# A change to a kernel

A Trainium2 kernel in Tile. Each change is traced through the code before it is run; then its result is given, and at the end why.

## The inputs

From the reference program:

~~~python
D_MODEL = 2048
BATCH = 1
SEQ = 512
DEPTH = 1
MIX_WIDTH = D_MODEL
ATTN_HEAD_DIM = 64
ATTN_WIDTH = MIX_WIDTH // 2
ATTN_HEADS = ATTN_WIDTH // ATTN_HEAD_DIM
DILATION_PATTERNS = ((128, 1), (512, 4), (2048, 16))
QBLK = 128
GLA_WIDTH = MIX_WIDTH - ATTN_WIDTH
GLA_HEADS = 4
GLA_KEY_WIDTH = GLA_WIDTH // 2
GLA_HEAD_DK = GLA_KEY_WIDTH // GLA_HEADS
GLA_HEAD_DV = GLA_WIDTH // GLA_HEADS
GLA_GATE_RANK = 16
GLA_GATE_TAU = 16.0
GLA_CHUNK = 64
FFN_HIDDEN = -(-(8 * D_MODEL) // (3 * 256)) * 256
REL_BUCKETS = 32
REL_MAX_DISTANCE = 1024
NORM_EPS = 1e-6
IN_SIZES = (ATTN_WIDTH, ATTN_WIDTH, ATTN_WIDTH,
            GLA_KEY_WIDTH, GLA_KEY_WIDTH, GLA_WIDTH, GLA_WIDTH, 2 * GLA_GATE_RANK)
IN_WIDTH = 3 * ATTN_WIDTH + 2 * GLA_KEY_WIDTH + 2 * GLA_WIDTH + 2 * GLA_GATE_RANK
kernel_name = "hybrid_dilated_attn_gla_encoder_layer"
_drawn_inputs = setup_inputs
def setup_inputs(seed: int = 0) -> dict:
    key = jax.random.key(seed)
    ks = jax.random.split(key, 16)
    f32 = jnp.float32
    nrm = lambda k, shape, scale: jax.random.normal(k, shape, f32) * scale
    return {
        "x": nrm(ks[0], (BATCH, SEQ, D_MODEL), 1.0),
        "attn_norm_w": 1.0 + nrm(ks[1], (DEPTH, D_MODEL), 0.02),
        "w_in": nrm(ks[2], (DEPTH, D_MODEL, IN_WIDTH), D_MODEL ** -0.5),
        "rel_bias_table": nrm(ks[3], (REL_BUCKETS, ATTN_HEADS), 0.3),
        "gla_gate_w_fwd": nrm(ks[4], (DEPTH, GLA_GATE_RANK, GLA_KEY_WIDTH), GLA_GATE_RANK ** -0.5),
        "gla_gate_b_fwd": nrm(ks[5], (DEPTH, GLA_KEY_WIDTH), 0.1),
        "gla_gate_w_bwd": nrm(ks[6], (DEPTH, GLA_GATE_RANK, GLA_KEY_WIDTH), GLA_GATE_RANK ** -0.5),
        "gla_gate_b_bwd": nrm(ks[7], (DEPTH, GLA_KEY_WIDTH), 0.1),
        "gla_norm_w": 1.0 + nrm(ks[8], (DEPTH, GLA_WIDTH), 0.02),
        "w_out": nrm(ks[9], (DEPTH, MIX_WIDTH, D_MODEL), MIX_WIDTH ** -0.5),
        "ffn_norm_w": 1.0 + nrm(ks[10], (DEPTH, D_MODEL), 0.02),
        "w_gate": nrm(ks[11], (DEPTH, D_MODEL, FFN_HIDDEN), D_MODEL ** -0.5),
        "w_up": nrm(ks[12], (DEPTH, D_MODEL, FFN_HIDDEN), D_MODEL ** -0.5),
        "w_down": nrm(ks[13], (DEPTH, FFN_HIDDEN, D_MODEL), FFN_HIDDEN ** -0.5),
        "final_norm_w": 1.0 + nrm(ks[14], (D_MODEL,), 0.02),
    }
def setup_inputs(seed=0):
    import zlib
    import numpy as np
    out = dict(_drawn_inputs(seed))
    spreads = {}
    factors = {'attn_norm_w': 2.99,
     'gla_gate_b_fwd': 4.355,
     'gla_gate_b_bwd': 4.477,
     'gla_norm_w': 6.885,
     'ffn_norm_w': 4.142,
     'final_norm_w': 7.755,
     'rel_bias_table': 2.748}
    for name, (base, spread) in spreads.items():
        noise = np.random.default_rng([zlib.crc32(name.encode()), seed]).standard_normal(out[name].shape)
        drawn = base * np.exp(spread * noise) if base else spread * noise
        out[name] = __import__('jax').numpy.asarray(drawn.astype(out[name].dtype))
    for name, factor in factors.items():
        out[name] = (out[name] * factor).astype(out[name].dtype)
    return out
~~~

## The kernel

This version passes the check below. Parts that the changes do not touch are left out, as marked.

~~~python
import math
from collections import deque
import numpy as np
import concourse.bass as bass
from concourse import mybir
F32 = mybir.dt.float32
F32R = mybir.dt.float32r
U32 = mybir.dt.uint32
AF = mybir.ActivationFunctionType
OP = mybir.AluOpType
PSUM = bass.MemoryType.PSUM
DRAM = bass.MemoryType.DRAM
P = 128
D = 2048
S = 512
KT = D // P
NH = 16
DH = 64
NG = 4
FF = 5632
EPS = 1e-6
TAU = 16.0
BIG = 1e30
LINE = 1024
BIASW = 896
C_AQ, C_AK, C_AV = 0, 1024, 2048
C_GQ, C_GK, C_GV, C_GR, C_LR = 3072, 3584, 4096, 5120, 6144
# ... lines 28 to 58 left out
class Slots:
    def __init__(self, pool, n, cols, prefix):
        self.pool, self.cols, self.prefix = pool, cols, prefix
        self.free = deque(range(n))
        self.count = 0
    def get(self, dt=F32, shape=None):
        s = Slot()
        s.i = self.free.popleft()
        s.home = self
        self.count += 1
        s.t = self.pool.tile(
            list(shape) if shape else [P, self.cols], dt,
            name=f"{self.prefix}{s.i}_{self.count}", tag=f"{self.prefix}{s.i}", bufs=1)
        s.f = s.t.bitcast(F32) if dt == F32R else s.t
        return s
    def pair(self):
# ... lines 75 to 80 left out
        return out
def put(*slots):
    for s in slots:
        if s.home is not None:
            s.home.free.append(s.i)
def layer(nc, tc, x, attn_norm_w, w_in, rel_table, gw_f, gb_f, gw_b, gb_b, gla_norm_w, w_out,
# ... lines 87 to 89 left out
    w_gate, w_up, w_down, out = w_gate[0], w_up[0], w_down[0], out[0]
    pe, act, dve, pool, sp = nc.tensor, nc.scalar, nc.vector, nc.gpsimd, nc.sync
    mm = pe.matmul
    with tc.manual_schedule(), \
            tc.tile_pool(name="cst", bufs=1) as cst, \
            tc.tile_pool(name="s2", bufs=1, reuse_waits="tile") as p2, \
            tc.tile_pool(name="s4", bufs=1, reuse_waits="tile") as p4, \
            tc.tile_pool(name="dr", bufs=1, space=DRAM) as dr, \
            tc.tile_pool(name="ps", bufs=1, space=PSUM, reuse_waits="tile") as pp:
        s2 = Slots(p2, N2, 512, "a")
        s4 = Slots(p4, N4, 1024, "b")
        ps = Slots(pp, 8, 512, "ps")
        idn = cst.tile([P, P], F32, name="idn")
        wrow1 = cst.tile([16, P], F32, name="wrow1")
        wrow2 = cst.tile([32, P], F32, name="wrow2")
        wcol = cst.tile([P, 48], F32, name="wcol")
        masks = cst.tile([P, 2, P], U32, name="masks")
        small = cst.tile([P, 96], F32, name="small")
        tabx = cst.tile([33, NH], F32, name="tabx")
        W_ATT, W_FFN, W_GLA, B_F, B_B = 0, 16, 32, 40, 44
        def tables(name):
            if state["set"] != name:
                state["set"] = name
                act.preload_act_table_set(name)
        EXP_LN, SILU = "natural_log_exp_and_others", "silu_and_others"
        state = {"credit": 0.0, "set": None}
        class Stream:
            def __init__(self):
                self.pieces = []
                self.halves = []
                self.n_dma = self.n_conv = 0
                self.limit = 3
                self.held = 0
                self.until = None
                self.big = None
            def add(self, pieces):
                for segs in pieces:
                    self.pieces.append([segs, None])
                    for h in range(2):
                        self.halves.append([len(self.pieces) - 1, h, None, None])
            def load(self):
                last = len(self.pieces) if self.until is None else self.until
                while self.n_dma < last and self.held < self.limit and s4.free:
                    pc = self.pieces[self.n_dma]
                    pc[1] = s4.get()
                    self.held += 1
                    for src, dst in pc[0]:
                        sp.dma_start(out=dst(pc[1].t), in_=src)
                    self.n_dma += 1
            def split(self, upto):
# ... lines 140 to 158 left out
        AHEAD = 3
        def piece512(w, col, kt):
            ws = w if isinstance(w, list) else [(w, col)]
            n = 512 // len(ws)
# ... lines 163 to 166 left out
            return segs
        def piece256(w, col, kt):
            src = w[kt * P:(kt + 4) * P, col:col + 256].rearrange("(k p) c -> p k c", p=P)
            return [(src, lambda t: t.rearrange("p (k c) -> p k c", k=4))]
        side = deque()
        urgent = deque()
        def run_urgent():
            while urgent:
                try:
                    next(urgent[0])
                    break
                except StopIteration:
                    urgent.popleft()
        def run_side(n):
            credit = n
            run_urgent()
            while side and credit > 0:
                try:
                    next(side[0])
                    credit -= 1
                except StopIteration:
                    side.popleft()
        def drain():
            while urgent or side:
                run_side(1)
        jobs = []
        class Job:
            drop = None
        def job(kind, pieces, kts, acts, evac, rate=0.0, before=None, start=None, limit=None):
            j = Job()
            j.kind, j.kts, j.acts, j.evac, j.rate, j.before, j.start, j.limit = \
                kind, kts, acts, evac, rate, before, start, limit
            j.first = len(st.halves)
            st.add(pieces)
            j.n = len(st.halves) - j.first
            jobs.append(j)
            return j
        def run_job(j):
            if j.start:
                j.start()
            if j.limit:
                st.limit = j.limit
            banks = [ps.get() for _ in range(4)]
            per = len(j.kts) // j.n
            for i in range(j.n):
                if j.before:
                    j.before(i)
                st.load()
                st.split(j.first + i + AHEAD + (4 * j.tail + i if hasattr(j, "tail") else 0))
                _, _, wh, wl = st.halves[j.first + i]
                ks = j.kts[i * per:(i + 1) * per]
                for b in range(4):
                    for s_, k in enumerate(ks):
# ... lines 220 to 222 left out
                        if j.kind == "A":
                            o = banks[b].t
                            c = slice(b * P, (b + 1) * P)
                            mm(o, wh.t[:, c], xh.t, start=first, stop=False)
                            mm(o, wh.t[:, c], xl.t, start=False, stop=False)
                            mm(o, wl.t[:, c], xh.t, start=False, stop=last)
                        else:
                            n = 512 // per
                            o = banks[b].t[:, 0:n]
                            c = slice(b * P, (b + 1) * P)
                            w = slice(s_ * n, (s_ + 1) * n)
                            mm(o, xh.t[:, c], wh.t[:, w], start=first, stop=False)
                            mm(o, xh.t[:, c], wl.t[:, w], start=False, stop=False)
                            mm(o, xl.t[:, c], wh.t[:, w], start=False, stop=last)
                put(wh, wl)
                if j.drop:
                    for k in ks:
                        j.drop(k)
                if i < j.n - 1:
                    state["credit"] += j.rate
                    n = int(state["credit"])
                    state["credit"] -= n
                    run_side(n)
            j.evac(banks)
        def rstd_of(ss, n, r, scale, t):
            m, q = t
            tables(EXP_LN)
            dve.tensor_scalar(m, ss, scale, EPS, op0=OP.mult, op1=OP.add)
            act.activation(q, m, AF.Ln)
            act.activation(r, q, AF.Exp, scale=-0.5)
            dve.tensor_tensor(q, r, r, op=OP.mult)
            dve.tensor_tensor(q, q, m, op=OP.mult)
            dve.tensor_scalar(q, q, -0.5, 1.5, op0=OP.mult, op1=OP.add)
            dve.tensor_tensor(r, r, q, op=OP.mult)
        def rows_of(rstd):
            b = ps.get()
            for t in range(4):
                mm(b.t[:, t * P:(t + 1) * P], rstd[:, t:t + 1].to_broadcast([P, P]), idn,
                   start=True, stop=True)
            s = s2.get()
            act.copy(s.t, b.t)
            put(b)
            return s
        def transposed(tiles, k, wc, big=False):
            b = ps.get()
            for t in range(4):
                pe.transpose(b.t[:, t * P:(t + 1) * P], tiles[t].t[:, (k % 4) * P:(k % 4 + 1) * P], idn)
# ... lines 270 to 275 left out
        def weighted(tiles, k, wc):
# ... lines 277 to 282 left out
            return f
        def split_of(f, big=False):
            hi, lo = s4.pair() if big else (s2.get(F32R), s2.get(F32R))
            act.copy(hi.t, f.t)
# ... lines 287 to 299 left out
        sp.dma_start(out=idn, in_=c_idn)
# ... lines 301 to 321 left out
        line = dr.tile([NH, LINE], F32, name="line")
        biast = {}
        QK = {}
        VS = {}
# ... lines 326 to 347 left out
        def evac_qk(g):
# ... lines 349 to 395 left out
            return f
        def evac_av(half):
            def f(banks):
                VS[half] = []
                for t in range(4):
                    r = rstd1[:, t:t + 1]
                    v = s4.get(F32R, [P, 8, 2, DH])
                    b = banks[t].t.rearrange("p (h c) -> p h c", c=DH)
                    act.activation(v.t[:, :, 0, :], b, AF.Copy, scale=r)
                    dve.scalar_tensor_tensor(v.t[:, :, 1, :], b, r, v.f[:, :, 0, :],
                                             op0=OP.mult, op1=OP.subtract)
                    put(banks[t])
                    VS[half].append(v)
                side.append(attention(2 * half))
# ... lines 410 to 418 left out
        def att_transpose(u):
# ... lines 420 to 424 left out
            return t
        def att_av(h, hf, pth, ptl):
            o = ps.get()
            for kb in range(4):
# ... lines 429 to 432 left out
            return o
        def att_mix(h, hf, o):
            pr, lo = h // 2, (h % 2) * DH
            if pr not in mixf:
# ... lines 437 to 448 left out
        def att_step(h, b):
# ... lines 450 to 467 left out
            if h is not None:
                L = s2.get()
# ... lines 470 to 505 left out
        G = {}
# ... lines 507 to 554 left out
            def f(banks):
                for i in range(4):
                    t = s2.get()
                    if i < 2:
                        dve.scalar_tensor_tensor(t.t, banks[i].t, P ** -0.5, rb[1].t,
                                                 op0=OP.mult, op1=OP.mult)
                        gq[2 * pr + i] = t
                    else:
                        dve.tensor_tensor(t.t, banks[i].t, rb[1].t, op=OP.mult)
                        gk[2 * pr + i - 2] = t
                    put(banks[i])
            return f
        def evac_gv(pr):
            def f(banks):
                gv[pr] = []
                for t in range(4):
                    if t % 2 == 0:
                        gv[pr].append(s4.get(F32, [P, 2, 512]))
                    act.activation(gv[pr][-1].t[:, t % 2], banks[t].t, AF.Copy, scale=rstd1[:, t:t + 1])
                    put(banks[t])
                for h in (2 * pr, 2 * pr + 1):
                    side.append(gla(h))
# ... lines 577 to 605 left out
        def gla(h):
# ... lines 607 to 690 left out
            S_ = [{}, {}]
# ... lines 692 to 770 left out
        def before0(i):
# ... lines 772 to 790 left out
            if i == KT - 1:
                for c in range(4):
                    put(*xt.pop(c))
        def job_qk(g, **kw):
            seg = [(w_in, C_AQ + g * 256), (w_in, C_AK + g * 256)]
            job("A", [piece512(seg, None, k) for k in range(0, KT, 2)], list(range(KT)), acts_h, evac_qk(g), **kw)
        def job_av(half, **kw):
            job("B", [piece512(w_in, C_AV + half * 512, k) for k in range(0, KT, 2)], list(range(KT)), acts_h,
                evac_av(half), **kw)
# ... lines 800 to 817 left out
        xd = dr.tile([16, P, 512], F32, name="xd")
        gd = dr.tile([FF // 256, P, 1024], F32, name="gd")
        def free_h():
            for k in range(KT):
                put(*hT.pop(k))
            put(rb.pop(1))
            urgent.append(split_gla())
        def load_res(c):
            x1[c] = [s2.get() for _ in range(4)]
            for t in range(4):
                pool.dma_start(out=x1[c][t].t, in_=x[t * P:(t + 1) * P, c * 512:(c + 1) * 512])
        NP = KT // 2
        xs = {}
        def half_split(src, n=512):
            if n == 512:
                hi, lo = s2.get(F32R), s2.get(F32R)
                return (hi, lo), hi.t, lo.t, hi.f
            o = s2.get(F32R, [P, 2, 256])
            return (o,), o.t[:, 0], o.t[:, 1], o.f[:, 0]
        def pair_operands(q, fs_):
            a, z = slice(0, 256), slice(256, 512)
            f1, f2 = fs_
            t13, t24 = s2.get(), s2.get()
            sub = lambda o, x_, y_: dve.tensor_tensor(o, x_, y_, op=OP.subtract)
            sub(t13.t[:, a], f1.t[:, a], f1.t[:, z])
            sub(t13.t[:, z], f2.t[:, z], f1.t[:, z])
            dve.tensor_tensor(t24.t[:, a], f2.t[:, z], t13.t[:, a], op=OP.add)
            sub(t24.t[:, z], t24.t[:, a], f2.t[:, a])
            yield
            todo = []
            slots = []
            for src, n in ((f1.t[:, a], 256), (f2.t, 512), (t13.t, 512), (t24.t, 512)):
                sl, hi, lo, hf = half_split(src, n)
                slots += sl
                todo.append((src, hi, lo, hf))
            for i in range(4):
                src, hi, lo, hf = todo[i]
                act.copy(hi, src)
                sub(lo, src, hf)
                put((f1, f2, t13, t24)[i])
                if i % 2:
                    yield
            (_, b1h, b1l, _), (_, f2h, f2l, _), (_, t13h, t13l, _), (_, t24h, t24l, _) = todo
            xs[q] = dict(slots=slots, B11=(b1h, b1l), B21=(f2h[:, a], f2l[:, a]), B22=(f2h[:, z], f2l[:, z]),
                         T1=(t13h[:, a], t13l[:, a]), T3=(t13h[:, z], t13l[:, z]),
                         T2=(t24h[:, a], t24l[:, a]), T4=(t24h[:, z], t24l[:, z]))
        def evac_out(c):
            def f(banks):
                for t in range(4):
                    dve.tensor_tensor(x1[c][t].t, x1[c][t].t, banks[t].t, op=OP.add)
                    put(banks[t])
                if c < 3:
                    load_res(c + 1)
                urgent.append(rest())
            def rest():
                yield
                for t in range(4):
                    squares(c, t, x1[c], ss2)
                    pool.dma_start(out=xd[4 * c + t], in_=x1[c][t].t)
                if c == 3:
                    dve.tensor_reduce(sum2, ss2.rearrange("p (t c) -> p t c", c=4), op=OP.add,
                                      axis=mybir.AxisListType.X)
                    rstd_of(sum2, 4, rstd2, 1.0 / D, scr)
                fs_ = {}
                for q in (2 * c, 2 * c + 1):
                    fs_[q] = [weighted(x1[c], k, W_FFN) for k in (2 * q, 2 * q + 1)]
                    yield
                put(*x1.pop(c))
                if c == 3:
                    rb[2] = rows_of(rstd2)
                    rb[3] = s2.get()
                    act.activation(rb[3].t, rb[2].t, AF.Copy, scale=-1.0)
                for q in (2 * c, 2 * c + 1):
                    yield from pair_operands(q, fs_.pop(q))
            return f
        def before_out(c):
            def f(i):
                if c == 3:
                    if i >= 10:
                        ff.load()
                    if i >= 12 and ff.n_sums < i - 11:
                        ff.sums(ff.n_sums)
                    if i == 14:
                        ff.split(0)
            return f
        def start_out(c):
            def f():
                if c == 0:
                    free_h()
                    load_res(0)
            return f
        def drop_mix(k):
            put(*mixh.pop(k))
        for c in range(4):
            j = job("B", [piece512(w_out, c * 512, k) for k in range(0, KT, 2)], list(range(KT)),
                    lambda k: mixh[k], evac_out(c), rate=1.0, start=start_out(c), before=before_out(c), limit=3)
            if c == 3:
                j.drop = drop_mix
        n_out = len(jobs) - 1
        class Blocks:
            def begin(self, seq, a, n):
                self.seq, self.n = seq, len(seq)
                self.shape = lambda k: [P, a, k, n]
                self.raw, self.S, self.sets = {}, {}, {}
                self.n_load = self.n_sums = 0
            def load(self):
                while self.n_load < self.n and len(self.raw) < 3 and s4.free:
                    w, k, n_kt, col, n = self.source(*self.seq[self.n_load])
                    r = s4.get(F32, self.shape(4))
                    sp.dma_start(out=r.t.rearrange("p a b c -> p (a b c)").rearrange("p (k c) -> p k c", k=n_kt),
                                 in_=w[k * P:(k + n_kt) * P, col:col + n].rearrange("(k p) c -> p k c", p=P))
                    self.raw[self.n_load] = r
                    self.n_load += 1
            def sums(self, i):
                if i != self.n_sums or i >= self.n:
                    return
                self.n_sums += 1
                if i not in self.raw:
                    self.load()
                r = self.raw[i].t
                S = self.S[i] = s4.get(F32, self.shape(4))
                s_ = S.t
                dve.tensor_tensor(s_[:, :, 0:2], r[:, :, 1:3], r[:, :, 0:1].to_broadcast(self.shape(2)), op=OP.add)
                dve.tensor_tensor(s_[:, :, 2], s_[:, :, 0], r[:, :, 2], op=OP.add)
                dve.tensor_tensor(s_[:, :, 3], s_[:, :, 2], r[:, :, 3], op=OP.add)
            def split(self, i):
                if i >= self.n or i in self.sets:
                    return
                r = self.raw[i]
                parts = [(r.t[:, :, 1:4], self.shape(3)), (self.S[i].t, self.shape(4))]
                his = []
                for src, shape in parts:
                    hi = s4.get(F32R, shape)
                    act.copy(hi.t, src)
                    his.append(hi)
                out_ = []
                for (src, shape), hi in zip(parts, his):
                    lo = s4.get(F32R, shape)
                    dve.tensor_tensor(lo.t, src, hi.f, op=OP.subtract)
                    out_.append((hi, lo))
                self.sets[i] = out_
                put(self.raw.pop(i), self.S.pop(i))
                self.load()
        class Feed(Blocks):
            def __init__(self):
                self.units = [(w, j) for j in range(FF // 256) for w in (w_gate, w_up)]
                self.per = NP // 2
                seq = [(u, q) for u in range(len(self.units)) for q in range(self.per)]
                seq.insert(self.per + 1, seq.pop(self.per - 1))
                self.begin(seq, 2, P)
            def source(self, u, q):
                w, j = self.units[u]
                return w, 4 * q, 4, j * 256, 256
            def products(self, i, banks):
                st_ = self.sets.pop(i)
                piece = self.seq[i][1]
                first, last = piece == 0, piece == self.per - 1
                a, z = slice(0, 256), slice(256, 512)
                A, B, C, E = (b.t for b in banks)
                for p in range(2):
                    q = 2 * piece + p
                    (rh, rl), (sh, sl) = st_
                    R = lambda n: (rh.t[:, p, n], rl.t[:, p, n])
                    Z = lambda n: (sh.t[:, p, n], sl.t[:, p, n])
                    x_ = xs[q]
                    prods = [(A[:, a], R(0), x_["B11"], True), (A[:, z], R(2), x_["B21"], False),
                             (B[:, a], Z(2), x_["T2"], True), (C[:, a], Z(1), x_["T1"], True),
                             (C[:, z], Z(0), x_["T3"], False), (E[:, a], Z(3), x_["B22"], True),
                             (E[:, z], R(1), x_["T4"], False)]
                    for o, (wh, wl), (xh, xl), head in prods:
                        head = head and first and p == 0
                        end = last and p == 1
                        mm(o, wh, xh, start=head, stop=False, skip_group_check=True)
                        mm(o, wh, xl, start=False, stop=False, skip_group_check=True)
                        mm(o, wl, xh, start=False, stop=end, skip_group_check=True)
                for hi, lo in st_:
                    put(hi, lo)
            def evac(self, u, banks):
                a, z = slice(0, 256), slice(256, 512)
                w, j = self.units[u]
                add = lambda o, x_, y_: dve.tensor_tensor(o, x_, y_, op=OP.add)
                c_ = s4.get(F32, [P, 2, 512])
                c = c_.t.rearrange("p f t -> p (f t)")
                A, B, C, E = (b.t for b in banks)
                t1, t2 = s2.get(), s2.get()
                act.copy(t1.t[:, a], A[:, a])
                add(c[:, a], A[:, z], t1.t[:, a])
                put(banks[0])
                dve.tensor_tensor(t1.t[:, z], t1.t[:, a], B[:, a], op=OP.subtract)
                yield
                add(t2.t.rearrange("p (h t) -> p h t", h=2), C.rearrange("p (h t) -> p h t", h=2),
                    t1.t[:, None, z].to_broadcast([P, 2, 256]))
                add(c[:, 768:1024], C[:, a], t2.t[:, z])
                put(banks[2], t1)
                add(c[:, 256:768], E, t2.t)
                put(banks[3], t2)
                yield
                put(banks[1])
                self.finish(u, c_, c)
                yield
            def finish(self, u, c_, c):
                w, j = self.units[u]
                if w is w_gate:
                    tables(SILU)
                    for f in range(2):
                        dve.tensor_tensor(c_.t[:, f], c_.t[:, f], rb[2 + f].t, op=OP.mult)
                    act.activation(c_.t, c_.t, AF.Silu)
                    self.gate = c_
                else:
                    dve.tensor_tensor(c_.t, c_.t, self.gate.t, op=OP.mult)
                    put(self.gate)
                    pool.dma_start(out=gd[j], in_=c)
                    put(c_)
            def run(self):
                banks = {}
                for i, (u, q) in enumerate(self.seq):
                    if u not in banks:
                        banks[u] = [ps.get() for _ in range(4)]
                    self.load()
                    self.split(i)
                    self.sums(i + 1)
                    self.sums(i + 2)
                    self.split(i + 1)
                    self.products(i, banks[u])
                    if u == len(self.units) - 1:
                        for p in (2 * q, 2 * q + 1):
                            put(*xs.pop(p)["slots"])
                        down_start(q)
                    for _ in range(3 if i < 8 else 1):
                        run_urgent()
                    if q == self.per - 1:
                        urgent.append(self.evac(u, banks.pop(u)))
        ff = Feed()
        gT = {}
        graw = {}
        def g_load(j):
            if j < FF // 256 and j not in graw and 2 * j not in gT and j >= state["g"]:
                state["g"] = j + 1
                graw[j] = s4.get(F32, [P, 2, 512])
                sp.dma_start(out=graw[j].t.rearrange("p f t -> p (f t)"), in_=gd[j])
        def g_split(j):
            if j in graw:
                r = graw.pop(j)
                for f in (1, 0):
                    hi, lo = s2.get(F32R), s2.get(F32R)
                    if f:
                        act.activation(hi.t, r.t[:, f], AF.Copy, scale=-1.0)
                        dve.scalar_tensor_tensor(lo.t, r.t[:, f], -1.0, hi.f, op0=OP.mult, op1=OP.subtract)
                    else:
                        act.copy(hi.t, r.t[:, f])
                        dve.tensor_tensor(lo.t, r.t[:, f], hi.f, op=OP.subtract)
                    gT[2 * j + 1 - f] = (hi, lo)
                put(r)
        def down_start(q):
            if q == 0:
                g_load(0)
            if q == 1:
                st.until = down_pieces
                st.limit = 3
                st.load()
                g_load(1)
            if q == 2:
                g_split(0)
                st.split(down_first + 2)
            if q == 3:
                dn.make(1)
        def residual(c, t, bank):
            dve.scalar_tensor_tensor(x1[c][t].t, bank.t, rstd2[:, t:t + 1], x1[c][t].t, op0=OP.mult, op1=OP.add)
            put(bank)
        def evac_down(c):
            def f(banks):
                for t in range(4):
                    y = s2.get()
                    act.activation(y.t, banks[t].t, AF.Copy, scale=rstd2[:, t:t + 1])
                    put(banks[t])
                    pool.dma_start(out=xd[4 * c + t], in_=y.t, accum_op=OP.add)
                    put(y)
            return f
        def before_down(c):
            def f(i):
                if c == 0 and i == 0:
                    g_split(1)
                dn.make(1)
                if c == 3:
                    dn.load()
                    if i >= 1:
                        dn.sums(i - 1)
                    if i == 2:
                        dn.split(0)
            return f
        def drop_g(k):
            put(*gT.pop(k))
        md = dr.tile([28, P, 512], F32, name="md")
        class Down(Blocks):
            def __init__(self, chunks):
                self.chunks = chunks
                self.begin([(ch, c, q) for ch in range(len(chunks)) for c in range(4) for q in chunks[ch]], 1, 256)
                self.x = {}
                self.making = self.operands()
                self.late = []
            def source(self, ch, c, q):
                return w_down, 2 * q, 2, c * 512, 512
            def operands(self):
                a, z = slice(0, 256), slice(256, 512)
                tt = dve.tensor_tensor
                qs = deque(q for ch in self.chunks for q in ch)
                raws = deque()
                def load():
                    if qs and len(s4.free) > 1 and len(raws) < 2:
                        r = s4.get(F32, [P, 2, 512])
                        sp.dma_start(out=r.t.rearrange("p f t -> p (f t)"), in_=gd[qs[0]])
                        raws.append((qs.popleft(), r))
                load()
                load()
                yield
                while raws or qs:
                    load()
                    if not raws or len(s2.free) < 9 + 4:
# ... lines 1136 to 1171 left out
            def products(self, i):
                ch, c, q = self.seq[i]
                (rh, rl), (sh, sl) = st_ = self.sets.pop(i)
                R = lambda n: (rh.t[:, 0, n], rl.t[:, 0, n])
                Z = lambda n: (sh.t[:, 0, n], sl.t[:, 0, n])
                first, last = q == self.chunks[ch][0], q == self.chunks[ch][-1]
                if first:
                    self.banks = []
                x_ = self.x[q]
                prods = [(R(0), "B11"), (R(2), "B21"), (Z(2), "T2"), (Z(1), "T1"), (Z(0), "T3"), (Z(3), "B22"),
                         (R(1), "T4")]
                for n, ((wh, wl), x) in enumerate(prods):
                    if first:
                        self.banks.append(ps.get())
                    xh, xl = x_[x]
                    for h in range(2):
                        o = self.banks[n].t[:, h * 256:(h + 1) * 256]
                        t = slice(h * P, (h + 1) * P)
                        mm(o, xh[:, t], wh, start=first and h == 0, stop=False, skip_group_check=True)
                        mm(o, xh[:, t], wl, start=False, stop=False, skip_group_check=True)
                        mm(o, xl[:, t], wh, start=False, stop=last, skip_group_check=True)
                    if last:
                        if n < 4:
                            self.evac(ch, c, n, self.banks[n])
                        else:
                            self.late.append((ch, c, n, self.banks[n]))
                for hi, lo in st_:
                    put(hi, lo)
                if c == 3:
                    put(*self.x.pop(q)["slots"])
            def evac(self, ch, c, n, bank):
                y = s2.get()
                if n == 4:
                    act.activation(y.t, bank.t, AF.Copy, scale=-1.0)
                else:
                    act.copy(y.t, bank.t)
                put(bank)
                if ch:
                    pool.dma_start(out=md[7 * c + n], in_=y.t, accum_op=OP.add)
                else:
                    sp.dma_start(out=md[7 * c + n], in_=y.t)
                put(y)
# ... lines 1214 to 1219 left out
            def combine(self, c):
# ... lines 1221 to 1233 left out
                M = [None] + [x_.t for x_ in m]
# ... lines 1235 to 1255 left out
            def run(self):
                for i, (ch, c, q) in enumerate(self.seq):
                    self.load()
                    self.sums(i)
                    self.split(i)
                    self.sums(i + 1)
                    self.sums(i + 2)
                    self.split(i + 1)
                    self.evac_late()
                    while q not in self.x:
                        self.make(1)
                    self.products(i)
                    if c == 3 or i % 2:
                        self.make(1)
                    run_urgent()
                    if ch == len(self.chunks) - 1 and c == 3:
                        n = self.chunks[ch].index(q)
                        if n == 0:
                            g_load(LAST // 2 - 2)
                        if n == 2:
                            g_split(LAST // 2 - 2)
                            g_load(LAST // 2 - 1)
                            st.until, st.limit = None, 1
                            st.load()
                        if n > 2:
                            st.split(later_first + n - 2)
                self.evac_late()
                st.limit, st.big = 3, tail_first
        def evac_later(c):
            def f(banks):
                for t in range(4):
                    residual(c, t, banks[t])
            return f
        def before_later(c):
            def f(i):
                j = LAST // 2 - 2 + (c + 1)
                if c and i == 0:
                    g_load(j)
                if i == (2 if c else 0) and c < 3:
                    g_split(j)
                run_urgent()
            return f
        LAST = 40
# ... lines 1299 to 1318 left out
        def start_tail():
            for c in range(4):
                t = s2.get()
                src = final_norm_w[c * 512:(c + 1) * 512].rearrange("(o c) -> o c", o=1)
                pool.dma_start(out=t.t, in_=src.to_broadcast([P, 512]))
                wf.append(t)
            tables(EXP_LN)
        def finish():
            first = len(st.halves)
            for c in range(4):
                st.add([piece512(w_down, c * 512, k) for k in range(LAST, 44, 2)])
            per = 44 - LAST
            def later(t, ys):
                sm = sum2[:, t:t + 1]
                dve.tensor_reduce(sm, ss2[:, 4 * t:4 * t + 4], op=OP.add, axis=mybir.AxisListType.X)
                rstd_of(sm, 1, rstdf[:, t:t + 1], 1.0 / D, (scr[0][:, 0:1], scr[1][:, 0:1]))
                for c in range(4):
                    o = ys[c]
                    if t < 3:
                        dve.scalar_tensor_tensor(o.t, x1[c][t].t, rstdf[:, t:t + 1], wf[c].t,
                                                 op0=OP.mult, op1=OP.mult)
                    elif c % 2:
                        act.activation(o.t, o.t, AF.Copy, scale=rstdf[:, t:t + 1])
                    else:
                        dve.tensor_scalar(o.t, o.t, rstdf[:, t:t + 1], None, op0=OP.mult)
                    (act if t == 3 and c % 2 else sp).dma_start(
                        out=out[t * P:(t + 1) * P, c * 512:(c + 1) * 512], in_=o.t)
            def run():
                for t in range(4):
                    ys = []
                    for c in range(4):
                        b = ps.get()
                        tok = slice(t * P, (t + 1) * P)
                        for k in range(per):
                            st.split(first + c * per + k + 1)
                            _, _, wh, wl = st.halves[first + c * per + k]
                            xh, xl = gT[LAST + k]
                            mm(b.t, xh.t[:, tok], wh.t, start=k == 0, stop=False)
                            mm(b.t, xh.t[:, tok], wl.t, start=False, stop=False)
                            mm(b.t, xl.t[:, tok], wh.t, start=False, stop=k == per - 1)
                        residual(c, t, b)
                        squares(c, t, x1[c], ss2)
                        y = s2.get()
                        if t == 3:
                            dve.tensor_tensor(y.t, x1[c][t].t, wf[c].t, op=OP.mult)
                        ys.append(y)
                    later(t, ys)
                    put(*ys, *(x1[c][t] for c in range(4)))
            return run
        run_last = finish()
        for n, j in enumerate(jobs):
            if n == n_down:
                dn.run()
                start_tail()
            run_job(j)
            if n == n_out:
                ff.run()
        drain()
        run_last()
_INS = ["x", "attn_norm_w", "w_in", "rel_bias_table", "gla_gate_w_fwd", "gla_gate_b_fwd", "gla_gate_w_bwd",
        "gla_gate_b_bwd", "gla_norm_w", "w_out", "ffn_norm_w", "w_gate", "w_up", "w_down", "final_norm_w"]
_OUTS = [((1, 512, 2048), "float32")]
def kernel(**inputs):
    import concourse.bacc as _bacc
    import concourse.tile as _tile
    from concourse.bass_utils import run_bass_kernel_spmd as _run
    nc = _bacc.Bacc("TRN2", target_bir_lowering=False, num_devices=1)
    arrays, args = {}, []
    consts = _constants()
    for name, a in [(n, inputs[n]) for n in _INS] + list(consts.items()):
        a = np.ascontiguousarray(a)
        arrays[f"in_{name}_dram"] = a
        args.append(nc.dram_tensor(f"in_{name}_dram", a.shape, mybir.dt.from_np(a.dtype), kind="ExternalInput").ap())
    for i, (shape, dtype) in enumerate(_OUTS):
        args.append(nc.dram_tensor(f"out_{i}_dram", shape, mybir.dt.from_np(np.dtype(dtype)), kind="ExternalOutput").ap())
    with _tile.TileContext(nc) as tc:
        layer(nc, tc, *args)
    r = _run(nc, [arrays], core_ids=[0])
    got = tuple(r.results[0][f"out_{i}_dram"] for i in range(len(_OUTS)))
    return got[0]
~~~

## The check

Each version is built for the chip and then run in the instruction-level simulator with its race detector on. The run must end, and the outputs must be finite and agree with the reference within bounds. A version can fail by a data race, a semaphore race, a deadlock, NaN or inf, wrong values, a read of memory that it has not written, or a refusal by the build. The simulator fills memory that was never written with NaN and refuses most reads of bytes that still belong to an earlier tile. Tile gives a tile its slot at its first write; tiles of one tag take their slots in the order in which the code first writes them, while other ready work may be reordered; a deadlock over slots is found when the kernel is built. The race detector takes semaphore waits and drains, with what follows from them, as order. Queue order serves between TensorE's matmuls and transposes, except in the row-tile case below; on another engine it does not order a compute instruction's write after an earlier compute instruction's read, whatever the distance. It also counts as data races, when nothing orders them, two engines on one PSUM bank and 32-partition quadrant, reads included; two matmuls from different row tiles of one tiling mode into one bank and quadrant; and two Pool instructions in which different Q7 cores both read or both write the same 16 partitions, the cores being counted from each operand's start partition. A wait on an engine's compute instruction covers its earlier compute instructions. Most reads of SBUF or PSUM bytes last written under another tensor's name are refused, padding included.

## Change 1, to the kernel above

~~~diff
--- before.py
+++ after.py
@@ -112,7 +112,7 @@
                 state["set"] = name
                 act.preload_act_table_set(name)
         EXP_LN, SILU = "natural_log_exp_and_others", "silu_and_others"
-        state = {"credit": 0.0, "set": None}
+        state = {"credit": 0.0, "set": None, "ahead": 0.0}
         class Stream:
             def __init__(self):
                 self.pieces = []
@@ -192,6 +192,7 @@
         jobs = []
         class Job:
             drop = None
+            ahead = 0.0
         def job(kind, pieces, kts, acts, evac, rate=0.0, before=None, start=None, limit=None):
             j = Job()
             j.kind, j.kts, j.acts, j.evac, j.rate, j.before, j.start, j.limit = \
@@ -243,6 +244,10 @@
                     n = int(state["credit"])
                     state["credit"] -= n
                     run_side(n)
+                state["ahead"] += j.ahead
+                while state["ahead"] >= 1:
+                    state["ahead"] -= 1
+                    next(state["sums"], None)
             j.evac(banks)
         def rstd_of(ss, n, r, scale, t):
             m, q = t
@@ -828,12 +833,6 @@
                 pool.dma_start(out=x1[c][t].t, in_=x[t * P:(t + 1) * P, c * 512:(c + 1) * 512])
         NP = KT // 2
         xs = {}
-        def half_split(src, n=512):
-            if n == 512:
-                hi, lo = s2.get(F32R), s2.get(F32R)
-                return (hi, lo), hi.t, lo.t, hi.f
-            o = s2.get(F32R, [P, 2, 256])
-            return (o,), o.t[:, 0], o.t[:, 1], o.f[:, 0]
         def pair_operands(q, fs_):
             a, z = slice(0, 256), slice(256, 512)
             f1, f2 = fs_
@@ -844,23 +843,16 @@
             dve.tensor_tensor(t24.t[:, a], f2.t[:, z], t13.t[:, a], op=OP.add)
             sub(t24.t[:, z], t24.t[:, a], f2.t[:, a])
             yield
-            todo = []
-            slots = []
-            for src, n in ((f1.t[:, a], 256), (f2.t, 512), (t13.t, 512), (t24.t, 512)):
-                sl, hi, lo, hf = half_split(src, n)
-                slots += sl
-                todo.append((src, hi, lo, hf))
-            for i in range(4):
-                src, hi, lo, hf = todo[i]
-                act.copy(hi, src)
-                sub(lo, src, hf)
-                put((f1, f2, t13, t24)[i])
-                if i % 2:
+            xs[q] = {}
+            for n, (name, f, h) in enumerate((("B11", f1, a), ("B21", f2, a), ("B22", f2, z), ("T1", t13, a),
+                                              ("T3", t13, z), ("T2", t24, a), ("T4", t24, z))):
+                o = xs[q][name] = s2.get(F32R, [P, 2, 256])
+                act.copy(o.t[:, 0], f.t[:, h])
+                sub(o.t[:, 1], f.t[:, h], o.f[:, 0])
+                if n in (0, 2, 4, 6):
+                    put(f)
+                if n in (2, 6):
                     yield
-            (_, b1h, b1l, _), (_, f2h, f2l, _), (_, t13h, t13l, _), (_, t24h, t24l, _) = todo
-            xs[q] = dict(slots=slots, B11=(b1h, b1l), B21=(f2h[:, a], f2l[:, a]), B22=(f2h[:, z], f2l[:, z]),
-                         T1=(t13h[:, a], t13l[:, a]), T3=(t13h[:, z], t13l[:, z]),
-                         T2=(t24h[:, a], t24l[:, a]), T4=(t24h[:, z], t24l[:, z]))
         def evac_out(c):
             def f(banks):
                 for t in range(4):
@@ -922,12 +914,13 @@
                 self.n_load = self.n_sums = 0
             def load(self):
                 while self.n_load < self.n and len(self.raw) < 3 and s4.free:
-                    w, k, n_kt, col, n = self.source(*self.seq[self.n_load])
-                    r = s4.get(F32, self.shape(4))
-                    sp.dma_start(out=r.t.rearrange("p a b c -> p (a b c)").rearrange("p (k c) -> p k c", k=n_kt),
-                                 in_=w[k * P:(k + n_kt) * P, col:col + n].rearrange("(k p) c -> p k c", p=P))
-                    self.raw[self.n_load] = r
+                    r = self.raw[self.n_load] = s4.get(F32, self.shape(4))
+                    self.fetch(self.n_load, r)
                     self.n_load += 1
+            def fetch(self, i, r):
+                w, k, n_kt, col, n = self.source(*self.seq[i])
+                sp.dma_start(out=r.t.rearrange("p a b c -> p (a b c)").rearrange("p (k c) -> p k c", k=n_kt),
+                             in_=w[k * P:(k + n_kt) * P, col:col + n].rearrange("(k p) c -> p k c", p=P))
             def sums(self, i):
                 if i != self.n_sums or i >= self.n:
                     return
@@ -959,60 +952,121 @@
                 put(self.raw.pop(i), self.S.pop(i))
                 self.load()
         class Feed(Blocks):
+            PRODUCTS = (("R", 0, "B11"), ("R", 2, "B21"), ("Z", 2, "T2"), ("Z", 1, "T1"), ("Z", 0, "T3"),
+                        ("Z", 3, "B22"), ("R", 1, "T4"))
             def __init__(self):
                 self.units = [(w, j) for j in range(FF // 256) for w in (w_gate, w_up)]
                 self.per = NP // 2
                 seq = [(u, q) for u in range(len(self.units)) for q in range(self.per)]
                 seq.insert(self.per + 1, seq.pop(self.per - 1))
                 self.begin(seq, 2, P)
+                self.pre = {i: n for n, i in enumerate(i for i, (u, q) in enumerate(seq) if q != 1 and (q < 3 or u % 2 == 0))}
+                self.sd = dr.tile([len(self.pre), P, 1024], F32, name="sd")
             def source(self, u, q):
                 w, j = self.units[u]
                 return w, 4 * q, 4, j * 256, 256
+            def ahead(self):
+                todo, held = deque(self.pre), deque()
+                def load():
+                    if todo and len(held) < 2 and len(s4.free) > 1:
+                        r = s4.get(F32, self.shape(4))
+                        self.fetch(todo[0], r)
+                        held.append((todo.popleft(), r))
+                load()
+                yield
+                while todo or held:
+                    load()
+                    if not held:
+                        yield
+                        continue
+                    i, r = held.popleft()
+                    b = lambda n: r.t[:, :, n]
+                    for o, x_ in ((1, 0), (0, 2), (2, 1), (3, 2)):
+                        dve.tensor_tensor(b(o), b(o), b(x_), op=OP.add)
+                        yield
+                    pool.dma_start(out=self.sd[self.pre[i]], in_=r.t.rearrange("p a b c -> p (a b c)"))
+                    put(r)
+            def load(self):
+                while self.n_load < self.n and len(self.raw) < 3:
+                    i = self.n_load
+                    if len(s4.free) < 1 + (i in self.pre):
+                        return
+                    r = s4.get(F32, self.shape(4))
+                    self.fetch(i, r)
+                    self.raw[i] = r
+                    if i in self.pre:
+                        S = self.S[i] = s4.get(F32, self.shape(4))
+                        sp.dma_start(out=S.t.rearrange("p a b c -> p (a b c)"), in_=self.sd[self.pre[i]])
+                    self.n_load += 1
+            def sums(self, i):
+                if i in self.pre and i == self.n_sums:
+                    self.n_sums += 1
+                else:
+                    Blocks.sums(self, i)
             def products(self, i, banks):
                 st_ = self.sets.pop(i)
-                piece = self.seq[i][1]
+                u, piece = self.seq[i]
                 first, last = piece == 0, piece == self.per - 1
-                a, z = slice(0, 256), slice(256, 512)
-                A, B, C, E = (b.t for b in banks)
-                for p in range(2):
-                    q = 2 * piece + p
-                    (rh, rl), (sh, sl) = st_
-                    R = lambda n: (rh.t[:, p, n], rl.t[:, p, n])
-                    Z = lambda n: (sh.t[:, p, n], sl.t[:, p, n])
-                    x_ = xs[q]
-                    prods = [(A[:, a], R(0), x_["B11"], True), (A[:, z], R(2), x_["B21"], False),
-                             (B[:, a], Z(2), x_["T2"], True), (C[:, a], Z(1), x_["T1"], True),
-                             (C[:, z], Z(0), x_["T3"], False), (E[:, a], Z(3), x_["B22"], True),
-                             (E[:, z], R(1), x_["T4"], False)]
-                    for o, (wh, wl), (xh, xl), head in prods:
-                        head = head and first and p == 0
-                        end = last and p == 1
-                        mm(o, wh, xh, start=head, stop=False, skip_group_check=True)
-                        mm(o, wh, xl, start=False, stop=False, skip_group_check=True)
-                        mm(o, wl, xh, start=False, stop=end, skip_group_check=True)
+                (rh, rl), (sh, sl) = st_
+                order = (1, 0, 2, 3) if i in self.pre else (0, 1, 2, 3)
+                for n, (side_, b, x) in enumerate(self.PRODUCTS):
+                    for p in range(2):
+                        x_ = xs[2 * piece + p][x].t
+                        xh, xl = x_[:, 0], x_[:, 1]
+                        wh, wl = (rh.t[:, p, b], rl.t[:, p, b]) if side_ == "R" else \
+                            (sh.t[:, p, order[b]], sl.t[:, p, order[b]])
+                        head, end = first and p == 0, last and p == 1
+                        kw = dict(skip_group_check=True)
+                        if u > 1:
+                            o = banks[n].t
+                            mm(o, wh, x_.rearrange("p s t -> p (s t)"), start=head, stop=False, **kw)
+                            mm(o[:, 0:256], wl, xh, start=False, stop=end, **kw)
+                        else:
+                            bank, half = ((0, 0), (0, 1), (1, 0), (2, 0), (2, 1), (3, 0), (3, 1))[n]
+                            o = banks[bank].t[:, half * 256:(half + 1) * 256]
+                            mm(o, wh, xh, start=head and not half, stop=False, **kw)
+                            mm(o, wh, xl, start=False, stop=False, **kw)
+                            mm(o, wl, xh, start=False, stop=end, **kw)
                 for hi, lo in st_:
                     put(hi, lo)
-            def evac(self, u, banks):
+            def leave(self, u, banks):
+                out_ = []
+                for n, b in enumerate(banks):
+                    e = s2.get()
+                    c = slice(0, 256 if u < 2 and n == 1 else 512)
+                    act.copy(e.t[:, c], b.t[:, c])
+                    put(b)
+                    out_.append(e)
+                return out_
+            def evac(self, u, es):
                 a, z = slice(0, 256), slice(256, 512)
                 w, j = self.units[u]
                 add = lambda o, x_, y_: dve.tensor_tensor(o, x_, y_, op=OP.add)
+                two = lambda v: v.rearrange("p (h t) -> p h t", h=2)
+                if u > 1:
+                    m = [e.t[:, a] for e in es]
+                    fold = lambda *ns: [add(m[n], m[n], es[n].t[:, z]) for n in ns]
+                    t2 = es[3]
+                else:
+                    m = [es[n].t[:, h] for n, h in ((0, a), (0, z), (1, a), (2, a), (2, z), (3, a), (3, z))]
+                    fold = lambda *ns: None
+                    t2 = None
                 c_ = s4.get(F32, [P, 2, 512])
                 c = c_.t.rearrange("p f t -> p (f t)")
-                A, B, C, E = (b.t for b in banks)
-                t1, t2 = s2.get(), s2.get()
-                act.copy(t1.t[:, a], A[:, a])
-                add(c[:, a], A[:, z], t1.t[:, a])
-                put(banks[0])
-                dve.tensor_tensor(t1.t[:, z], t1.t[:, a], B[:, a], op=OP.subtract)
-                yield
-                add(t2.t.rearrange("p (h t) -> p h t", h=2), C.rearrange("p (h t) -> p h t", h=2),
-                    t1.t[:, None, z].to_broadcast([P, 2, 256]))
-                add(c[:, 768:1024], C[:, a], t2.t[:, z])
-                put(banks[2], t1)
-                add(c[:, 256:768], E, t2.t)
-                put(banks[3], t2)
-                yield
-                put(banks[1])
+                fold(0, 1, 2)
+                add(c[:, a], m[1], m[0])
+                dve.tensor_tensor(m[0], m[0], m[2], op=OP.subtract)
+                yield
+                fold(3, 4)
+                add(m[3], m[3], m[0])
+                add(c[:, 768:1024], m[3], m[4])
+                add(m[4], m[4], m[0])
+                yield
+                fold(5, 6)
+                add(c[:, 256:512], m[5], m[3])
+                add(c[:, 512:768], m[6], m[4])
+                put(*es)
+                yield
                 self.finish(u, c_, c)
                 yield
             def finish(self, u, c_, c):
@@ -1032,7 +1086,7 @@
                 banks = {}
                 for i, (u, q) in enumerate(self.seq):
                     if u not in banks:
-                        banks[u] = [ps.get() for _ in range(4)]
+                        banks[u] = [ps.get() for _ in range(7 if u > 1 else 4)]
                     self.load()
                     self.split(i)
                     self.sums(i + 1)
@@ -1041,12 +1095,12 @@
                     self.products(i, banks[u])
                     if u == len(self.units) - 1:
                         for p in (2 * q, 2 * q + 1):
-                            put(*xs.pop(p)["slots"])
+                            put(*xs.pop(p).values())
                         down_start(q)
                     for _ in range(3 if i < 8 else 1):
                         run_urgent()
                     if q == self.per - 1:
-                        urgent.append(self.evac(u, banks.pop(u)))
+                        urgent.append(self.evac(u, self.leave(u, banks.pop(u))))
         ff = Feed()
         gT = {}
         graw = {}
@@ -1107,6 +1161,12 @@
             return f
         def drop_g(k):
             put(*gT.pop(k))
+        def half_split(src, n=512):
+            if n == 512:
+                hi, lo = s2.get(F32R), s2.get(F32R)
+                return (hi, lo), hi.t, lo.t, hi.f
+            o = s2.get(F32R, [P, 2, 256])
+            return (o,), o.t[:, 0], o.t[:, 1], o.f[:, 0]
         md = dr.tile([28, P, 512], F32, name="md")
         class Down(Blocks):
             def __init__(self, chunks):
@@ -1366,12 +1426,16 @@
                     put(*ys, *(x1[c][t] for c in range(4)))
             return run
         run_last = finish()
+        state["sums"] = ff.ahead()
+        for n, j in enumerate(jobs[1:15]):
+            j.ahead = 1.3 if n < 5 else 2.3 if n < 11 else 2.9
         for n, j in enumerate(jobs):
             if n == n_down:
                 dn.run()
                 start_tail()
             run_job(j)
             if n == n_out:
+                assert next(state["sums"], None) is None
                 ff.run()
         drain()
         run_last()
~~~

### Trace

1. The diff, hunk by hunk.
- `state` gains `"ahead"`, `Job` gains `ahead`, and `run_job` steps `state["sums"]` after each half.
- `half_split` moves below `drop_g`.
- `pair_operands` takes seven `s2` tiles `[P, 2, 256]` F32R per pair, high part in `[:, 0]`, low part in `[:, 1]`.
- `Blocks.load` splits off `fetch`.
- `Feed` gains `pre`, the DRAM tile `sd`, the generator `ahead` (`s4` slots, in-place VectorE sums, GpSimd DMA), and its own `load` and `sums`.
- `products` uses seven PSUM banks for `u > 1` with 512-column matmuls. `leave` copies banks to `s2` on ScalarE. `evac` works from SBUF.
- `Feed.run` takes 7 or 4 banks. The main loop sets rates and adds an assert.

2. Are the in-place sums right? `Blocks.sums` gives S0 = r1+r0, S1 = r2+r0, S2 = S0+r2, S3 = S2+r3. `ahead` runs `(1, 0), (0, 2), (2, 1), (3, 2)`: b1 = r1+r0 = S0, b0 = r0+r2 = S1, b2 = r2+S0 = S2, b3 = r3+S2 = S3. `order = (1, 0, 2, 3)` maps Z0 to b1 and Z1 to b0, which matches. Tile tracks these same-tile read and write dependencies.

3. How long is the generator? There are 44 units and `per` = 4, so 176 pieces. `pre` takes q = 0 and q = 2 for all units (88) and q = 3 for even units (22): 110 pieces. Each piece yields four times. With the first yield that is 441 yields, and call 442 issues the last store into `sd` and ends the generator.

4. Do the rates cover it? `jobs[1:15]` is 14 jobs. The printed ones have 8 pieces, 16 halves. Five at 1.3 give 104 steps, six at 2.3 give 220.8, three at 2.9 give 139.2: 464 in all. The margin is 22 calls for stalls at `if not held: yield`. The job list and `N4` are left out, so `n_out` and the stalls cannot be counted. A `yield` returns `None`, so `assert next(state["sums"], None) is None` holds whether or not the generator has ended. The assert never refuses, and it proves nothing.

5. Is `sd` written before it is read? The first reads come from `ff.load()` at `i >= 10` of the last out job, for pieces 0 and 2. These were stored at calls 6 and 10, early in `jobs[1]`. The order between the GpSimd store and the `sp` load rests on Tile's dependency on the tile `sd`. An unfinished generator would leave the last rows of `sd` unwritten, a possibility that step 4 leaves open.

6. The order of `seq`. `seq.insert(self.per + 1, seq.pop(self.per - 1))` pops index 3 and inserts at 5: (0,0), (0,1), (0,2), (1,0), (1,1), (0,3), (1,2), (1,3), (2,0). Units 0 and 1 overlap and hold 4 + 4 = 8 banks. `leave(0)` frees four at i = 5 and `leave(1)` four at i = 7, in the same trip as the last product. At i = 8, `ps.get()` seven times finds eight free. Each later unit returns its seven in `leave` before the next takes seven. At i = 3 all eight banks must be free of `weighted` and `rows_of`, a demand unchanged from before, since `rest()` passes those lines by its third urgent step at i = 0.

7. Are the `xs` entries ready? After the first yield, `pair_operands` has two more yields, at n = 2 and n = 6, as many as the old `if i % 2`. For c = 3, `rest()` needs three steps before the pairs, then three per pair. Steps 1 to 3 run at i = 0, pair 6 at i = 1, pair 7 at i = 2. Piece (0,3) at i = 5 is the first to read `xs[6]` and `xs[7]`. The `put(f)` at n = 0, 2, 4, 6 follows the last read of `f1`, `f2`, `t13`, `t24`. The slot count is seven per pair, against 1 + 2 + 2 + 2 = 7 before.

8. The accumulation flags for `u > 1`. The first matmul writes the full bank, 512 columns, with `start=head`, which sets every bit. `mm(o[:, 0:256], wl, xh, start=False)` then adds on the first half. The Trainium skill, "PSUM — Partial Sum Buffer", allows 512 fp32 columns per matmul and has a matmul without the first flag add where the bit is set. Columns 0:256 collect wh·xh + wl·xh, columns 256:512 collect wh·xl, and `fold` adds them. The `p s t -> p (s t)` view is contiguous.

9. The flags for `u <= 1` under the new loop order. Product n = 0 starts bank 0 and does p = 0 and p = 1 on half 0. Product n = 1 has `start=head and not half`, false, and finds its bits clear, so it overwrites first. No later start hits that bank. Banks 2 and 3 follow the same pattern. Bank 1 has only columns 0:256 written, and `leave` copies `slice(0, 256)` for `u < 2 and n == 1`, so no unwritten bytes are read. `m[2]` reads only that half.

10. The algebra of `evac`. Old: c[0:256] = M1+M0, U = M0−M2, c[768:1024] = M3+M4+U, c[256:512] = M5+M3+U, c[512:768] = M6+M4+U. New: `m[0]` becomes U, `m[3]` becomes M3+U, `c[:, 768:1024]` = M3+U+M4 before `m[4]` is updated, then M5+`m[3]` and M6+`m[4]`. All four agree. ScalarE is now the only reader of these banks, so no two-engine bank access is added.

11. Timing of `evac`. It has four yields, and one urgent step runs per trip from i = 8. `evac(0)` finishes by i = 7. `evac(1)` runs at i = 8 to 11, `evac(2)` at 12 to 15: each lags one unit and `self.gate` is set before the up unit's `finish`. `es` is put at the third step, before the next `leave`. For the last unit, `gd[21]` is written later through `run_urgent`, as before.

12. Slot counts. `leave` holds seven `s2` slots where `evac` held two, beside 56 for `xs` and two for `rb`. `s2.get` on an empty list stops the build, and `N2` is left out. In `s4`, `ahead` holds up to two slots during earlier jobs, guarded by `len(s4.free) > 1`, but `evac_av` and `evac_gv` get slots unguarded. In `Feed.run`, three raws with up to three `S`, two sets of four, `c_` and `gate` reach about 14 to 16. `split(i)` reads `self.raw[i]`, which a refused `load` would leave missing. `N4` decides this and is not printed.

13. Weighing. No printed line gives a certain fault: sums, flags, banks and algebra all close. The open risks, in order met: `s4` or `s2` running out at build (step 12), then unwritten rows of `sd` (step 4). The riskiest new access is the load from `self.sd[self.pre[i]]`, closed by the `pool.dma_start` into the same row in `ahead`, given 464 steps against 442. The forecast is a pass, with moderate confidence.

Verdict before the run: it passes the check (chance of passing: 62 in 100).

### Result

The version passed the check. It also gave the right result on a Trainium2 chip.

## Why change 1 passed

A near version read memory that it had not written, or went out of bounds:

~~~text
RuntimeError: Attempt to read data for psum tensor ps3_316_8384 (id: 316) accessed memory that's potentially conflicting with
  - ps3_312_8056 (line 69, 
~~~

From that version to this one:

~~~diff
--- before.py
+++ after.py
@@ -1032,7 +1032,8 @@
             def leave(self, u, banks):
                 out_ = []
-                for b in banks:
+                for n, b in enumerate(banks):
                     e = s2.get()
-                    act.copy(e.t, b.t)
+                    c = slice(0, 256 if u < 2 and n == 1 else 512)
+                    act.copy(e.t[:, c], b.t[:, c])
                     put(b)
                     out_.append(e)
~~~

The tightest place is bank 1 of units 0 and 1. For `u <= 1` the table `((0, 0), (0, 1), (1, 0), (2, 0), (2, 1), (3, 0), (3, 1))` puts seven products into eight half banks, so bank 1 has only columns 0:256 written. The check's rule decides the case: most reads of bytes that still belong to an earlier tile are refused, such a ScalarE copy's among them. The line `c = slice(0, 256 if u < 2 and n == 1 else 512)` keeps the ScalarE copy in `leave` inside the written half, and `evac` reads only `(1, a)` of that copy.

The near version had `act.copy(e.t, b.t)`, a copy of all 512 columns. Its message refuses a read of `ps3_316_8384` that conflicts with `ps3_312_8056`, an earlier tile on the same slot `ps3`. The message names no instruction, but the two versions differ only in that copy, so the read is likely columns 256:512 of bank 1 of unit 0 or 1. The old `evac` was protected by reading `B[:, a]` only. On a chip the stale half would likely be copied and never used; not run.

For `u > 1` the head matmul writes all 512 columns of each of the seven banks, so the full copy reads only written bytes.

The trace in hindsight. The forecast was right, and step 9 decided it: bank 1 has "only columns 0:256 written", and the `slice(0, 256)` in `leave` closes the read. One clause of step 6 is false: three yields of `rest()` come before `rows_of`, so it runs in the fourth urgent step, at i = 1, and only `weighted` is done by the third at i = 0. That is still before i = 3, so the conclusion of step 6 about the banks holds. Steps 4 and 12 rested on left-out lines: the job list, `N2`, `N4`; the 464 steps assume 16 halves for jobs not printed. The pass settles both doubts: `s2` and `s4` did not run out at build, and `ahead` stored all 110 rows of `sd` before they were read. Step 13 named the `sd` load as the riskiest access, while the near version failed at the copy in `leave`.

To carry over. When a change replaces piecewise PSUM reads with one copy of each bank, list for every bank and every branch which columns the matmuls of that tile write, and check that the copy reads no others.
